# A change to a kernel

A Trainium2 kernel in raw Bass. Each change is traced through the code before it is run; then its result is given, and at the end why.

## The inputs

From the reference program:

~~~python
D_MODEL = 1024
BATCH = 1
SEQ = 512
DEPTH = 2
HEAD_DIM = 64
NSA_HEADS = 8
NSA_KV_HEADS = 2
NSA_WIDTH = NSA_HEADS * HEAD_DIM
NSA_KV_WIDTH = NSA_KV_HEADS * HEAD_DIM
CMP_BLOCK = 32
CMP_STRIDE = 16
CMP_HIDDEN = 256
SEL_BLOCK = 64
SEL_TOPK = 16
WINDOW = 512
NSA_Q_BLOCK = 64
DIFF_HEADS = 4
DIFF_QK_WIDTH = 2 * DIFF_HEADS * HEAD_DIM
DIFF_V_WIDTH = DIFF_HEADS * 2 * HEAD_DIM
DIFF_Q_BLOCK = 128
D_FF = -(-8 * D_MODEL // (3 * 256)) * 256
ROPE_THETA = 500000.0
ROPE_FRACTION = 4
ALPHA = (2 * DEPTH) ** 0.25
BETA = (8 * DEPTH) ** -0.25
EPS = 1e-5
NEG_INF = -1e30
FORCE_SCORE = 1e9
IN_SIZES = (NSA_WIDTH, NSA_KV_WIDTH, NSA_KV_WIDTH, NSA_KV_WIDTH, NSA_KV_WIDTH,
            NSA_KV_WIDTH, NSA_KV_WIDTH, NSA_HEADS * 3,
            DIFF_QK_WIDTH, DIFF_QK_WIDTH, DIFF_V_WIDTH, 2 * D_MODEL)
IN_COLS = sum(IN_SIZES)
kernel_name = "hybrid_nsa_diffattn_deepnorm_adaln"
_drawn_inputs = setup_inputs
def setup_inputs(seed: int = 0) -> dict:
    key = jax.random.key(seed)
    ks = jax.random.split(key, 24)
    nrm = lambda k, shape, s: jax.random.normal(k, shape, jnp.float32) * s
    L = DEPTH
    return {
        "x": nrm(ks[0], (BATCH, SEQ, D_MODEL), 1.0),
        "c": nrm(ks[1], (BATCH, D_MODEL), 1.0),
        "w_ada": nrm(ks[2], (L, D_MODEL, 6 * D_MODEL), 0.1 * D_MODEL ** -0.5),
        "b_ada": nrm(ks[3], (L, 6 * D_MODEL), 0.01),
        "w_in": nrm(ks[4], (L, D_MODEL, IN_COLS), D_MODEL ** -0.5),
        "cmp_pe_k": nrm(ks[5], (L, CMP_BLOCK, HEAD_DIM), 0.1),
        "cmp_w1_k": nrm(ks[6], (L, CMP_BLOCK * HEAD_DIM, CMP_HIDDEN), (CMP_BLOCK * HEAD_DIM) ** -0.5),
        "cmp_w2_k": nrm(ks[7], (L, CMP_HIDDEN, HEAD_DIM), CMP_HIDDEN ** -0.5),
        "cmp_pe_v": nrm(ks[8], (L, CMP_BLOCK, HEAD_DIM), 0.1),
        "cmp_w1_v": nrm(ks[9], (L, CMP_BLOCK * HEAD_DIM, CMP_HIDDEN), (CMP_BLOCK * HEAD_DIM) ** -0.5),
        "cmp_w2_v": nrm(ks[10], (L, CMP_HIDDEN, HEAD_DIM), CMP_HIDDEN ** -0.5),
        "diff_lambda": nrm(ks[11], (L, 4, HEAD_DIM), 0.1),
        "diff_norm_g": 1.0 + nrm(ks[12], (L, 2 * HEAD_DIM), 0.02),
        "w_branch_nsa": nrm(ks[13], (L, NSA_WIDTH, D_MODEL), BETA * NSA_WIDTH ** -0.5),
        "w_branch_diff": nrm(ks[14], (L, DIFF_V_WIDTH, D_MODEL), BETA * DIFF_V_WIDTH ** -0.5),
        "w_out": nrm(ks[15], (L, D_MODEL, D_MODEL), BETA * D_MODEL ** -0.5),
        "ln1_g": 1.0 + nrm(ks[16], (L, D_MODEL), 0.02),
        "ln1_b": nrm(ks[17], (L, D_MODEL), 0.01),
        "w_ffn_in": nrm(ks[18], (L, D_MODEL, 2 * D_FF), D_MODEL ** -0.5),
        "w_ffn_out": nrm(ks[19], (L, D_FF, D_MODEL), BETA * D_FF ** -0.5),
        "ln2_g": 1.0 + nrm(ks[20], (L, D_MODEL), 0.02),
        "ln2_b": nrm(ks[21], (L, D_MODEL), 0.01),
    }
def setup_inputs(seed=0):
    import zlib
    import numpy as np
    out = dict(_drawn_inputs(seed))
    spreads = {}
    factors = {'b_ada': 5.884,
     'cmp_pe_k': 8.0,
     'cmp_w1_k': 8.0,
     'cmp_w2_k': 7.938,
     'cmp_pe_v': 8.0,
     'cmp_w1_v': 3.2,
     'diff_lambda': 4.672,
     'diff_norm_g': 28.269,
     'ln1_b': 3.658,
     'ln2_b': 3.727}
    for name, (base, spread) in spreads.items():
        noise = np.random.default_rng([zlib.crc32(name.encode()), seed]).standard_normal(out[name].shape)
        drawn = base * np.exp(spread * noise) if base else spread * noise
        out[name] = __import__('jax').numpy.asarray(drawn.astype(out[name].dtype))
    for name, factor in factors.items():
        out[name] = (out[name] * factor).astype(out[name].dtype)
    return out
~~~

## The kernel

This version passes the check below. Parts that the changes do not touch are left out, as marked.

~~~python
import math
from contextlib import ExitStack
import numpy as np
import concourse.bass as bass
from concourse import mybir
D_MODEL, SEQ, DEPTH = 1024, 512, 2
HEAD_DIM, NSA_HEADS, DIFF_HEADS = 64, 8, 4
NSA_WIDTH, NSA_KV_WIDTH = 512, 128
CMP_BLOCK, CMP_STRIDE, CMP_HIDDEN = 32, 16, 256
D_FF = -(-8 * D_MODEL // (3 * 256)) * 256
ROPE_THETA, ROPE_FRACTION = 500000.0, 4
ALPHA = (2 * DEPTH) ** 0.25
# ... lines 13 to 17 left out
LAMBDA_INIT = [0.8 - 0.6 * math.exp(-0.3 * l) for l in range(DEPTH)]
P = 128
TT = SEQ // P
KD = D_MODEL // P
KF = D_FF // P
NC = (SEQ - CMP_BLOCK) // CMP_STRIDE + 1
NCP = 32
KJ = CMP_BLOCK * HEAD_DIM // P
V_ADA, V_LN1G, V_LN1B, V_LN2G, V_LN2B, V_NORM, V_PEK, V_PEV, V_ROWS = 0, 48, 56, 64, 72, 80, 81, 97, 113
C_COS, C_SIN, C_ID, C_ANY, C_LAM = 0, 512, 1024, 1152, 1154
C_MASKS = C_LAM + DEPTH
# ... lines 29 to 59 left out
NQ = 3
SLOT = KD * P
def ready_counts():
    total, out = [0] * NS, []
    for g in range(DEPTH * len(JOBS)):
# ... lines 65 to 71 left out
    return (f"fo{int(name[2:]) // FO_PARTS}" if name[:2] == "fo"
            else f"yd{name[2:]}" if name[:2] == "br" else name)
# ... lines 74 to 81 stand in the diff
        return (last - first) * (VSG_WIDTH if name in VSG else VD_WIDTH)
# ... lines 83 to 89 stand in the diff
        if reader(job) == name:
            nl, ni = divmod(l * len(SPLIT) + i + NQ - 1, len(SPLIT))
            if nl < DEPTH and SPLIT[ni] not in FIRST_SPLIT + FOURTH_SPLIT and (nl, SPLIT[ni]) not in FIRST_LAYER_SPLIT:
                out.append((nl, SPLIT[ni]))
    return out
RAW = ["ksl", "kwn"] + [f"{a}{i}" for a in ("kd", "qd") for i in range(4)]
ROPE = ["ksl", "kwn"] + [f"{a}{i}" for a in ("qn", "kd", "qd") for i in range(4)]
# ... lines 97 to 116 left out
ADA_GROUPS = [(0, j) for j in range(2, 6)] + [(l, j) for l in range(1, DEPTH) for j in range(6)]
# ... lines 118 to 123 left out
FIRST = ("kc", "vc", "ksl")
PAIRS = KD // 2
ROW_LOADS, VEC_LOADS = 8 * DEPTH, 4 * DEPTH
NA = 2
# ... lines 128 to 135 left out
def build(nc, x, w_ada, b_ada, c, w_in, pe_k, w1_k, w2_k, pe_v, w1_v, w2_v, lam, norm_g,
          w_bn, w_bd, w_o, ln1_g, ln1_b, w_f1, w_f2, ln2_g, ln2_b, consts, out):
    fp32, fp32r, bf16 = mybir.dt.float32, mybir.dt.float32r, mybir.dt.bfloat16
    ALU, ACT, AX = mybir.AluOpType, mybir.ActivationFunctionType, mybir.AxisListType
    ctx = ExitStack()
    with ctx:
        def sb(name, shape, dt=fp32):
            return ctx.enter_context(nc.sbuf_tensor(name, shape, dt))
        def sem(name):
            return ctx.enter_context(nc.semaphore(name))
# ... lines 146 to 152 left out
        def at(name, first, n, dt=fp32):
            return nc.alloc_sbuf_tensor_at(name, [P, n, SEQ], dt, offset=arena_at + 4 * SEQ * first)
# ... lines 155 to 180 left out
        u_hi = at("u_hi", 46, KD, fp32r)
        u_lo = at("u_lo", 46 + KD, KD, fp32r)
        mix_hi = at("mix_hi", 20, KD, fp32r)
        mix_lo = at("mix_lo", 20 + KD, KD, fp32r)
        squares_of = at("squares0", 20, KD), at("squares1", 46, KD)
# ... lines 186 to 192 stand in the diff
        ada_acc3 = at("ada_acc3", 44, 2)[:, :, :].rearrange("p a n -> p (a n)")
        ada_first = [at(f"ada_first{j}", first, KD) for j, first in enumerate((0, 8, 36, 16))]
        probs = probs_all[:, :, :].rearrange("p (r h) k -> p r h k", r=2)
        probsT = probsT_all[:, :, :].rearrange("p (r h) k -> p r h k", r=2)
        k_dup = k_dup_all[:, :, :].rearrange("p (b g) t -> p b g t", b=2)
        vd_tok = vd_all[:, :, :]
        v_tok = v_all[:, :, :].rearrange("p a (i n) -> p (a i) n", n=256)
        kc2 = kc2_all[:, :, :].rearrange("p (w g) t -> p w g t", w=2)
        flat = flat_all[:, :, :].rearrange("p (w a) (b n) -> p w (a b) n", w=2, n=2 * NCP)
# ... lines 202 to 206 left out
        lam_in = lam_in_all[:, 0, :].rearrange("p (l a d) -> p l a d", l=DEPTH, a=4)
# ... lines 208 to 216 left out
        raw = sb("raw", [P, 2, SEQ])
        t1 = sb("t1", [P, SEQ])[:, :]
# ... lines 219 to 221 left out
        v_cmp = sb("v_cmp", [P, 2, 256])
# ... lines 223 to 226 left out
        d_mix = sb("d_mix", [P, 2])
        d_sq = sb("d_sq", [P, TT * 4])
        sil = raw[:, :, :]
        cst = sb("cst", [P, C_MASKS])
        cos, sin, ident = cst[:, C_COS:C_COS + SEQ], cst[:, C_SIN:C_SIN + SEQ], cst[:, C_ID:C_ID + P]
        ident_b = sb("ident_b", [P, P], bf16)
        mask_b = sb("mask_b", [P, P + TT * P], bf16)
# ... lines 234 to 237 left out
        vec = sb("vec", [P, DEPTH, V_ROWS])
        lam_s = sb("lam_s", [P, DEPTH, 2])
        neg_lam = sb("neg_lam", [P, DEPTH])
        norm_s = sb("norm_s", [P, DEPTH])
        w2k = sb("w2k", [P, DEPTH, 2, 2, HEAD_DIM])
        w2v = sb("w2v", [P, DEPTH, 2, HEAD_DIM])
        c_silu = sb("c_silu", [P, KD])
        ada_acc = sb("ada_acc", [P, D_MODEL])
        ada = sb("ada", [P, DEPTH, 48])
        gate1 = sb("gate1", [P, DEPTH, 2, KD])
        mul_u = sb("mul_u", [P, 2, KD])
# ... lines 249 to 253 left out
        banks = ctx.enter_context(nc.psum_tensor("banks", [P, 8, SEQ], fp32))
# ... lines 255 to 259 left out
        rows_ps, cols_ps = banks[:, 6, :], banks[:, 7, :]
# ... lines 261 to 266 left out
        const_in = sem("const_in")
        x_in = [sem(f"x_in{j}") for j in range(PAIRS)]
        vec_in = sem("vec_in")
# ... lines 270 to 274 left out
        first_in = [sem(f"first_in{k}") for k in range(KD)]
        rows_summed = sem("rows_summed")
        rows_saved = sem("rows_saved")
        cols_turned = sem("cols_turned")
        pair_ready = sem("pair_ready")
        ada_ready = [sem(f"ada_ready{s}") for s in range(NA)]
        ada_added = sem("ada_added")
        ada_summed = sem("ada_summed")
        ada_saved = sem("ada_saved")
# ... lines 284 to 289 stand in the diff
        x_turned = sem("x_turned")
        x_saved = sem("x_saved")
# ... lines 292 to 305 left out
        u_high = sem("u_high")
        u_raw = sem("u_raw")
        mix_high = sem("mix_high")
        mix_ready = sem("mix_ready")
        merged_sum = sem("merged_sum")
        merged_high = sem("merged_high")
# ... lines 312 to 317 stand in the diff
        max_done = sem("max_done")
        exp_done = sem("exp_done")
# ... lines 320 to 386 left out
        def token_bank(i):
            return banks[:, 4 + i, :]
# ... lines 389 to 392 left out
        def cols(w, lo, hi):
            return w[:, lo:hi].rearrange("(k p) n -> p k n", p=P)
        def weights_in(eng, l, name):
            g = l * len(JOBS) + JOB_AT[name]
            eng.wait_ge(slot_ready[g % NS], READY[g])
# ... lines 398 to 404 stand in the diff
        def _(sp):
            def wait_read(l, name):
                sp.wait_ge(split_lo, split_job(l, name) + 1)
            def load_w1(l, n):
                if n == 0 and l == 0:
                    sp.wait_ge(x_turned, KD)
# ... lines 411 to 417 stand in the diff
                src = (w1_k, w1_v)[w][l, W1_ROWS * part:W1_ROWS * (part + 1), :]
                sp.dma_start(w1[:, w, 4 * part:4 * part + 4, :], src.rearrange("(j p) n -> p j n", p=P))\
                    .then_inc(w1_in, 16)
            def load(l, name):
# ... lines 422 to 426 left out
                if name in TOKEN_ROWS:
# ... lines 428 to 430 left out
                    for lo, hi in ([(IN_AT["vsl"], IN_AT["kwn"]), (IN_AT["vwn"], IN_AT["q_d"])] if name in VSG
                                   else [(IN_AT["v_d"], IN_AT["g_m"])]):
                        src = w_in[l, first * P:last * P, lo:hi].rearrange("(k p) n -> p k n", p=P)
                        sp.dma_start(dst[:, :, at:at + hi - lo], src).then_inc(slot_ready[s], 16)
# ... lines 435 to 451 left out
                for src in srcs:
                    n = src.shape[1]
                    dst = slot[:, k * P:(k + n) * P].rearrange("p (k n) -> p k n", n=P)
                    sp.dma_start(dst, src).then_inc(slot_ready[s], 16)
                    k += n
            def load_pair(j):
                part = slice(2 * P * j, 2 * P * (j + 1))
                sp.dma_start(x_tok[:, :, part], x[0, :, part].rearrange("(i p) n -> p i n", p=P)).then_inc(x_in[j], 16)
                for half in range(2):
                    rows = w_ada[0, 4 * P * half:4 * P * (half + 1), :]
                    for a in range(2):
                        src = rows[:, D_MODEL * a + 2 * P * j:D_MODEL * a + 2 * P * (j + 1)]
                        sp.dma_start(ada_first[j][:, 4 * half:4 * half + 4, 2 * P * a:2 * P * (a + 1)],
                                     src.rearrange("(k p) n -> p k n", p=P)).then_inc(first_in[2 * j + half], 16)
            sp.dma_start(c_rows[0:KD], c[0].rearrange("(k p) -> k p", p=P)).then_inc(c_loaded, 16)
            sp.dma_start(c_rows[KD:3 * KD], b_ada[0, 0:2 * D_MODEL].rearrange("(k p) -> k p", p=P)).then_inc(c_loaded, 16)
            sp.dma_start(cst[:, C_ID:C_MASKS], consts[:, C_ID:C_MASKS]).then_inc(ident_in, 16)
            load_pair(0)
            sp.wait_ge(first_in[0], 32)
            load(0, JOBS[0])
            load(0, JOBS[1])
            sp.wait_ge(first_in[1], 32)
            load_pair(1)
            load(0, JOBS[2])
            sp.wait_ge(first_in[2], 32)
            load_pair(2)
            sp.wait_ge(first_in[4], 32)
            load_pair(3)
            load(0, JOBS[3])
            sp.dma_start(cst[:, 0:C_ID], consts[:, 0:C_ID]).then_inc(const_in, 16)
            sp.dma_start(mask_in[:, :, :].rearrange("p a n -> p (a n)")[:, 0:P + TT * P],
                         consts[:, C_MASKS:C_COLS]).then_inc(const_in, 16)
# ... lines 484 to 489 left out
            for i in range(TT - 1):
                sp.wait_ge(out_dve, i + 1)
                sp.dma_start(out[0, i * P:(i + 1) * P, :], x_tok[:, i, :]).then_inc(stored, 16)
            for half in range(2):
                cut = slice(SEQ * half, SEQ * (half + 1))
                sp.wait_ge(out_dve, TT + half)
                sp.dma_start(out[0, (TT - 1) * P:TT * P, cut], x_tok[:, TT - 1, cut]).then_inc(stored, 16)
            sp.wait_ge(stored, 16 * (TT + 1))
        @block.gpsimd
        def _(pool):
            def load_slices(first, last):
                for n in range(first, last):
                    (l, j), k = ADA_GROUPS[n // KD], n % KD
                    if n >= NA:
                        pool.wait_ge(ada_added, n - NA + 1)
                    pool.dma_start(ada_ring[:, n % NA, :],
                                   w_ada[l, k * P:(k + 1) * P, j * D_MODEL:(j + 1) * D_MODEL])\
                        .then_inc(ada_ready[n % NA], 16)
            for l in range(DEPTH):
                for at, src in ((V_ADA, b_ada[l].rearrange("(m p) -> m p", p=P)),
                                (V_LN1G, ln1_g[l].rearrange("(m p) -> m p", p=P)),
                                (V_LN1B, ln1_b[l].rearrange("(m p) -> m p", p=P)),
                                (V_LN2G, ln2_g[l].rearrange("(m p) -> m p", p=P)),
                                (V_LN2B, ln2_b[l].rearrange("(m p) -> m p", p=P)),
                                (V_NORM, norm_g[l:l + 1, :]),
# ... lines 515 to 522 stand in the diff
        @block.scalar
        def _(act):
            count = [0]
            def link(ins):
                count[0] += 1
                ins.then_inc(act_chain, 1)
                act.wait_ge(act_chain, count[0])
            act.wait_ge(c_turned, 1)
# ... lines 531 to 547 stand in the diff
                        wait_tokens(act, ll, SPLIT[before])
                    elif part is None or part == FO_PARTS - 1:
                        wait_done(act, ll, reader(SPLIT[before]))
                    else:
                        act.wait_ge(part_read, (ll * KD + m) * (FO_PARTS - 1) + part + 1)
                nc.scalar.activation(split_slot(l, name)[0], src, ACT.Copy).then_inc(split_hi, 1)
            def prepare_behind(l, name):
                for job in prepared_at(l, name):
                    prepare(*job)
            def sub_layer_input(n, m, src, scale, bias):
                nc.scalar.activation(u_hi[:, m, :], src, ACT.Identity, bias=bias, scale=scale).then_inc(u_high, 1)
                if n * KD + m >= 2:
                    act.wait_ge(u_ready, n * KD + m - 1)
                nc.scalar.activation(raw[:, m % 2, :], src, ACT.Identity, bias=bias, scale=scale)\
                    .then_inc(u_raw, 1)
            for j in range(PAIRS):
                act.wait_ge(rows_summed, j + 1)
                nc.scalar.activation(first_rows, rows_ps, ACT.Copy).then_inc(rows_saved, 1)
                if j < 2:
                    prepare(0, ("kc", "ksl")[j])
# ... lines 568 to 577 stand in the diff
                wait_done(act, l, name)
                nc.scalar.activation(dst, bank_of(l, name), ACT.Copy, scale=scale)\
                    .then_inc(saved(l, name), 1)
            def save_raw(l, name, r, scale=1.0):
                prepare_behind(l, name)
                if r == 0:
                    act.wait_ge(u_ready, (2 * l + 1) * KD)
                elif r >= 2:
                    act.wait_ge(rope_done, l * 14 + ROPE.index(RAW[r - 2]) + 1)
                wait_done(act, l, name)
                nc.scalar.activation(raw[:, r % 2, :], bank_of(l, name), ACT.Copy, scale=scale)\
# ... lines 589 to 593 left out
            def layernorm(l, which):
# ... lines 595 to 611 left out
                nc.scalar.activation(ln_s[:, 2, :], ln_s[:, 2, :], ACT.Sqrt, bias=eps[:, :]).then_inc(std_ready, 1)
# ... lines 613 to 615 left out
                for m in range(0 if last else KD):
# ... lines 617 to 619 left out
                    sub_layer_input(n + 1, m, res[:, m, :], mul_u[:, w, m:m + 1], add_u[:, w, m:m + 1])
                if not last:
                    prepare(l + which, FOURTH_SPLIT[which])
            def residual(which, m):
                nc.scalar.activation(res[:, m, :], res[:, m, :], ACT.Identity, bias=add_r[:, which, m:m + 1],
                                     scale=mul_r[:, which, m:m + 1]).then_inc(res_ready, 1)
# ... lines 626 to 633 stand in the diff
                    nc.scalar.activation(kc2[0:64, 0, g, :], src, ACT.Copy)
# ... lines 635 to 643 stand in the diff
                    save_raw(l, name, r)
                if l == 0:
                    prepare(0, "vsg2")
                    prepare(0, "qn0")
                for name in VSG:
                    prepare_behind(l, name)
                for i in range(TT):
                    act.wait_ge(token_done, 2 * TT * l + i + 1)
                    nc.scalar.activation(gates[:, i, :, :].rearrange("p h b -> p (h b)"),
                                         token_bank(i)[:, 256:VSG_WIDTH], ACT.Copy)
                    nc.scalar.activation(v_tok[:, i, :], token_bank(i)[:, 0:256], ACT.Copy).then_inc(v_saved, 1)
                for i in range(4):
                    save(l, f"qn{i}", q_raw[:, i, :], HEAD_DIM ** -0.5)
                    if l:
                        residual(1, i)
                    if i == 1:
# ... lines 660 to 665 stand in the diff
                for r, name in enumerate(RAW[2:], 2):
                    save_raw(l, name, r, HEAD_DIM ** -0.5 if name[:2] == "qd" else 1.0)
                    if l and name[:2] == "kd":
# ... lines 669 to 674 stand in the diff
                        s = score_step(l, t)
                        N = (i + 1) * P
                        act.wait_ge(max_done, s + 1)
                        if kind == "cmp":
                            nc.scalar.activation(probs[:, s % 2, 0, 0:256], probs[:, s % 2, 0, 0:256],
                                                 ACT.Exp).then_inc(exp_done, 1)
# ... lines 681 to 713 left out
                nc.scalar.activation(d_sq[:, :], d_sq[:, :], ACT.Sqrt, bias=eps[:, :],
                                     scale=1.0 / (2 * HEAD_DIM)).then_inc(dstd_ready, 1)
# ... lines 716 to 719 left out
                def split_mixer(src, first):
                    for c in range(4):
                        nc.scalar.activation(mix_hi[:, first + c, :], src[:, c, :], ACT.Copy).then_inc(mix_high, 1)
# ... lines 723 to 745 left out
                for f in range(KF):
# ... lines 747 to 757 left out
                    nc.scalar.activation(h_hi[:, f, :], h_raw[:, f, :], ACT.Copy).then_inc(h_high, 1)
# ... lines 759 to 762 left out
        def _(dve):
            V = nc.vector
            count = [0]
            def link(ins):
                count[0] += 1
                ins.then_inc(dve_chain, 1)
                dve.wait_ge(dve_chain, count[0])
            def prepare(l, name):
                n = split_job(l, name)
                src = weights_in(dve, l, name)
                hi, lo = split_slot(l, name)
                dve.wait_ge(split_hi, n + 1)
                V.tensor_tensor(lo, src, hi.bitcast(fp32), ALU.subtract).then_inc(split_lo, 1)
            def prepare_behind(l, name):
                for job in prepared_at(l, name):
                    prepare(*job)
# ... lines 779 to 782 left out
            V.tensor_copy(vec[:, 0, 0:2 * KD], banks[:, 3, KD:3 * KD]).then_inc(vec_saved, 1)
# ... lines 784 to 787 left out
            def first_pair(j):
                at = ada[:, 0, 0:2 * KD].rearrange("p (a k) -> p a k", a=2)[:, :, 2 * j:2 * j + 2]
                bias = vec[:, 0, 0:2 * KD].rearrange("p (a k) -> p a k", a=2)[:, :, 2 * j:2 * j + 2]
# ... lines 791 to 794 left out
                V.tensor_scalar(mul_u[:, 0, 2 * j:2 * j + 2], ada[:, 0, KD + 2 * j:KD + 2 * j + 2], 1.0, None, ALU.add)\
                    .then_inc(pair_ready, 1)
            def add_ada(g, k):
                n = g * KD + k
                acc, w, c_k = ada_sum(g), ada_ring[:, n % NA, :], c_silu[:, k:k + 1]
                dve.wait_ge(ada_ready[n % NA], 16 * (n // NA + 1))
                if k == 0:
                    V.tensor_scalar(acc, w, c_k, None, ALU.mult).then_inc(ada_added, 1)
                else:
                    dve.wait_ge(ada_added, n)
                    V.scalar_tensor_tensor(acc, w, c_k, acc, ALU.mult, ALU.add).then_inc(ada_added, 1)
            def add_ada_ffn(n):
                add_ada(ADA_FFN + n // KD, n % KD)
            def save_ada(g):
# ... lines 809 to 819 left out
                V.memset(d_mix[:, 0:1], 0.0).then_inc(ada_saved, 1)
# ... lines 821 to 824 left out
            def fold(l, at_g, at_b, scale1, shift, to_u, to_r, signal):
# ... lines 826 to 831 left out
                V.memset(d_mix[:, 0:1], 0.0).then_inc(signal, 1)
            def rope(l, r, src, outs_of):
# ... lines 834 to 840 left out
                V.memset(d_mix[:, 1:2], 0.0).then_inc(rope_done, 1)
            def layernorm(l, which):
# ... lines 843 to 851 left out
                for m in range(KD):
# ... lines 853 to 858 left out
                    V.scalar_tensor_tensor(res[:, m, :], bank_of(l, names[m]), gate1[:, l, which, m:m + 1],
                                           res[:, m, :], ALU.mult, ALU.add).then_inc(saved(l, names[m]), 1)
# ... lines 861 to 878 left out
                    elif 2 <= m < KD - 1:
                        wait_saved(dve, l, names[m])
                        ins = V.tensor_tensor(t2, t2, res[:, m, :], ALU.add)
# ... lines 882 to 901 left out
                V.tensor_tensor(var_s, square_col, square_s, ALU.subtract).then_inc(var_ready, 1)
                dve.wait_ge(std_ready, n + 1)
                V.reciprocal(rstd_s, var_s).then_inc(rstd_saved, 1)
                for m in range(KD + 1):
                    if m < KD:
# ... lines 907 to 911 left out
                        V.tensor_tensor(res[:, m, :], res[:, m, :], rstd_ps, ALU.mult).then_inc(normed, 1)
# ... lines 913 to 917 left out
            def prepare_half(l, name, half):
                n, part = split_job(l, name), slice(half * SLOT // 2, (half + 1) * SLOT // 2)
                src = weights_in(dve, l, name)
                hi, lo = split_slot(l, name)
# ... lines 922 to 924 left out
            def normalize_out(n, mean_s, square_s, var_s, rstd_s):
# ... lines 926 to 939 left out
                V.tensor_tensor(var_s, out_var, square_s, ALU.subtract).then_inc(var_ready, 1)
# ... lines 941 to 953 left out
            def sub_layer_low(n, m):
                dve.wait_ge(u_high, n * KD + m + 1)
                dve.wait_ge(u_raw, n * KD + m + 1)
                V.tensor_tensor(u_lo[:, m, :], raw[:, m % 2, :], u_hi[:, m, :].bitcast(fp32), ALU.subtract)\
                    .then_inc(u_ready, 1)
            for j in range(PAIRS):
                save_x(2 * j)
                save_x(2 * j + 1)
# ... lines 962 to 990 stand in the diff
                V.tensor_tensor(mix_lo[:, k, :], src, mix_hi[:, k, :].bitcast(fp32), ALU.subtract)\
                    .then_inc(mix_ready, 1)
            def merged_low(l, m):
                dve.wait_ge(merged_high, l * KD + m + 1)
# ... lines 995 to 1041 stand in the diff
                    rope(l, 2 + i, q_raw[:, i, :], [(q_rot[:, i, :], slice(0, P))])
                    if l == 0:
                        add_ada(0, i)
                def save_hidden():
# ... lines 1046 to 1048 left out
                    for m in range(2):
                        last = V.tensor_copy(
                            hid_rep[:, m],
                            src[:, m, 1, :].rearrange("p (g n) -> p g n", g=2).unsqueeze(2)
                            .to_broadcast([P, 2, 4, NCP]))
# ... lines 1054 to 1059 stand in the diff
                            last = V.tensor_copy(
                                v_cmp[32 * r:32 * r + 32, g, 64 * r:64 * r + 64],
                                bank_of(l, "kv2")[32 * r:32 * r + 32, 64 + 64 * g:128 + 64 * g])
                    last.then_inc(saved(l, "kv2"), 1)
                for a, first, dst in (("kd", 6, kdT), ("qd", 10, qdT)):
                    for i in range(4):
                        prepare_behind(l, f"{a}{i}")
                        wait_saved(dve, l, f"{a}{i}")
                        rope(l, first + i, raw[:, RAW.index(f"{a}{i}") % 2, :], [(dst[:, i, :], slice(0, P))])
# ... lines 1069 to 1082 left out
                def mix(t):
                    if t:
# ... lines 1085 to 1088 left out
                        if kind == "cmp":
# ... lines 1090 to 1096 left out
                            V.tensor_tensor(p_all, p_all, coef[:, 0, :].unsqueeze(2).to_broadcast([P, 8, NCP]),
                                            ALU.mult).then_inc(mix_done, 1)
# ... lines 1099 to 1122 left out
                def maximum(t):
                    if t < STEPS:
# ... lines 1125 to 1142 left out
                        else:
                            V.tensor_reduce(neg_max[:, s % 2, 0:2 * E].rearrange("p (h e) -> p h e", h=2),
                                            scores[:, 0:2, 0:E * N].rearrange("p h (e n) -> p h e n", e=E),
                                            AX.X, ALU.max, negate=True).then_inc(max_done, 1)
# ... lines 1147 to 1157 left out
                def save_diff(i):
# ... lines 1159 to 1162 left out
                    link(V.tensor_tensor(od, diff_ps.rearrange("p (h e) -> p h e", h=4),
                                         d_rs[:, 0, :].unsqueeze(2).to_broadcast([P, 4, P]), ALU.mult))
                    V.memset(d_mix[:, 1:2], 0.0).then_inc(out_saved, 1)
                def square_diff(i):
                    sq, od = t2.rearrange("p (h e) -> p h e", h=4), q_raw[:, :, i * P:(i + 1) * P]
                    link(V.tensor_tensor(sq, od, od, ALU.mult))
                    ins = V.tensor_reduce(d_sq[:, 4 * i:4 * i + 4], sq, AX.X, ALU.add)
                    if i == TT - 1:
                        ins.then_inc(dsq_ready, 1)
                    else:
                        link(ins)
                for t in range(STEPS):
# ... lines 1175 to 1180 stand in the diff
                    if SEQUENCE[t][0] and SEQUENCE[t][1] == DIFF_SAVE:
                        save_diff(SEQUENCE[t][0] - 1)
                    elif SEQUENCE[t][0] and SEQUENCE[t][1] == DIFF_SQUARE:
# ... lines 1184 to 1193 left out
                for i in range(TT):
                    od = q_raw[:, :, i * P:(i + 1) * P]
                    V.tensor_tensor(od, od, d_sq[:, 4 * i:4 * i + 4].unsqueeze(2).to_broadcast([P, 4, P]),
                                    ALU.mult).then_inc(dnorm_ready, 1)
# ... lines 1198 to 1201 left out
                for i in range(TT):
                    dve.wait_ge(turn_done, turn_step(l, STEPS + i) + 1)
                    V.tensor_scalar(q_raw[:, :, i * P:(i + 1) * P],
                                    turned[:, i % 2, :].rearrange("p (h t) -> p h t", h=4),
                                    norm_s[:, l:l + 1], None, ALU.mult).then_inc(turn_dve, 1)
# ... lines 1207 to 1211 left out
                for m in range(KD):
# ... lines 1213 to 1217 left out
                    V.tensor_tensor(t1, bank_of(l, f"yn{m}"), gm(m), ALU.mult).then_inc(saved(l, f"yn{m}"), 1)
# ... lines 1219 to 1223 left out
                    V.tensor_tensor(merged_raw[:, m, :], t1, t2, ALU.add).then_inc(merged_sum, 1)
# ... lines 1225 to 1232 left out
                for f in range(KF + 1):
# ... lines 1234 to 1243 left out
                    if f:
                        dve.wait_ge(h_high, l * KF + f)
                        V.tensor_tensor(h_lo[:, f - 1, :], h_raw[:, f - 1, :],
                                        h_hi[:, f - 1, :].bitcast(fp32), ALU.subtract).then_inc(h_ready, 1)
# ... lines 1248 to 1252 left out
        def _(pe):
            M = nc.tensor.matmul
# ... lines 1255 to 1260 left out
            def turn_x(k):
                pe.wait_ge(x_in[k // 2], 16)
                if k >= 3:
                    pe.wait_ge(u_ready, k - 2)
                elif k == 1:
                    pe.wait_ge(vec_saved, 1)
                for i in range(TT):
                    last = nc.tensor.transpose(banks[:, 2 + k % 3, i * P:(i + 1) * P],
                                               x_tok[:, i, k * P:(k + 1) * P], ident)
                last.then_inc(x_turned, 1)
            def sum_rows(j, half):
                pe.wait_ge(first_in[2 * j + half], 32)
                if j and not half:
                    pe.wait_ge(rows_saved, j)
                for g in range(4):
                    k = 4 * half + g
                    last = M(rows_ps[32 * g:32 * g + 32, :], c_pad[:, k, :], ada_first[j][:, k, :],
                             start=half == 0, stop=half == 1)
                if half:
                    last.then_inc(rows_summed, 1)
            def turn_columns(j):
                pe.wait_ge(rows_saved, j + 1)
                for m in range(4):
                    last = nc.tensor.transpose(cols_ps[:, P * m:P * (m + 1)], first_rows[:, P * m:P * (m + 1)], ident)
                last.then_inc(cols_turned, 1)
            def first_products(name, k):
                pe.wait_ge(u_ready, k + 1)
                if k == 0:
                    take_split(0, name)
                last = product(bank_of(0, name), split_slot(0, name), (u_hi, u_lo), k, k, k == 0, k == KD - 1)
                if k == KD - 1:
                    done(0, name, last)
            pe.wait_ge(c_loaded, 32)
            nc.tensor.transpose(banks[:, 3, 0:3 * KD], c_rows, ident[0:3 * KD, 0:3 * KD]).then_inc(c_turned, 1)
# ... lines 1295 to 1327 left out
            def block_mean(l, which):
                wait_saved(pe, l, ("wo0", "fo0")[which])
                M(shift_ps, ones[:, :], res[:, 0, :], start=True, stop=True).then_inc(shift_done, 1)
# ... lines 1331 to 1341 left out
            def project_first(l, names, src, high, ready, count):
                out = [take_bank(l, name) for name in names]
                sh, sl = src
                for k in range(KD):
                    block = slice(k * P, (k + 1) * P)
                    pe.wait_ge(high, count + k + 1)
                    if k == KD - 1:
                        for j, (name, bank) in enumerate(zip(names, out)):
# ... lines 1350 to 1352 left out
                            if j == 0:
                                pe.wait_ge(ready, count + k + 1)
# ... lines 1355 to 1511 left out
            def mean_and_variance(l, which):
# ... lines 1513 to 1567 left out
                nc.tensor.transpose(mean_turned, ln_rows[:, 0, :], ident).then_inc(mean_col_turned, 1)
                pe.wait_ge(square_rows_saved, n + 1)
                nc.tensor.transpose(square_turned, ln_rows[:, 1, :], ident).then_inc(square_col_turned, 1)
                pe.wait_ge(mean_saved, n + 1)
                spread(mean_ps, 0).then_inc(mean_spread, 1)
                keep_busy(2)
# ... lines 1574 to 1598 stand in the diff
                if l:
                    project_first(l, FIRST, (u_hi, u_lo), u_high, u_ready, 2 * l * KD)
                project(l, "kwn")
                wait_saved(pe, l, "ksl")
# ... lines 1603 to 1606 left out
                for name in [f"{a}{i}" for a in ("kd", "qd") for i in range(4)]:
                    project(l, name)
                    if name == "kd0":
                        turn_hidden(l)
                    elif name == "kd1":
# ... lines 1612 to 1617 stand in the diff
                for t in range(STEPS + 2):
                    if t < STEPS:
# ... lines 1620 to 1727 left out
~~~

## The check

Each version is built for the chip and then run in the instruction-level simulator with its race detector on. The run must end, and the outputs must be finite and agree with the reference within bounds. A version can fail by a data race, a semaphore race, a deadlock, NaN or inf, wrong values, a read of memory that it has not written, or a refusal by the build. The simulator fills memory that was never written with NaN and refuses most reads of bytes that still belong to an earlier tile.

## Change 1, to the kernel above

~~~diff
--- before.py
+++ after.py
@@ -74,8 +74,8 @@
 def blocks_of(name):
     part = int(name[2:]) % FO_PARTS if name[:2] == "fo" else None
     return KD if part is None else FO_AT[part + 1] - FO_AT[part]
-def is_fourth(l, name):
-    return name == FOURTH_SPLIT[0] or (name == FOURTH_SPLIT[1] and l > 0)
+def is_fourth(name):
+    return name in FOURTH_SPLIT
 def width_of(name):
     if name in TOKEN_ROWS:
         first, last = TOKEN_ROWS[name]
@@ -83,7 +83,7 @@
     return blocks_of(name) * P
 FIRST_SPLIT = ("fa1", "ksl")
 FOURTH_SPLIT = ("fb1", "kwn")
-FIRST_LAYER_SPLIT = [(0, name) for name in ("kwn", "vsg0", "vsg1", "vsg2", "qn0")]
+FIRST_LAYER_SPLIT = [(0, name) for name in ("kwn", "vsg0", "vsg1", "vsg2", "qn0")] + [(1, "vsg0")]
 def prepared_at(l, name):
     out = []
     for i, job in enumerate(SPLIT):
@@ -186,7 +186,7 @@
         x_all = at("x_tok", 28, KD)
         mask_in = at("mask_in", 24, 2)
         vec_in_all = at("vec_rows", 26, 1)
-        lam_in_all = at("lam_in", 27, 1)
+        lam_in_all = at("lam_in", 15, 1)
         out_add_all = at("out_add", 54, 2)
         out_mul_all = at("out_mul", 56, 2)
         c_in_all = at("c_in", 44, 1)
@@ -284,6 +284,9 @@
         setup_done = sem("setup_done")
         vec_turned = sem("vec_turned")
         vec_saved = sem("vec_saved")
+        vec_ready = sem("vec_ready")
+        v_clear = sem("v_clear")
+        k_spread = sem("k_spread")
         c_ready = sem("c_ready")
         lam_summed = sem("lam_summed")
         lam_exp = sem("lam_exp")
@@ -312,6 +315,7 @@
         h_high = sem("h_high")
         h_ready = sem("h_ready")
         kc2_ready = sem("kc2_ready")
+        vc2_ready = sem("vc2_ready")
         flat_ready = sem("flat_ready")
         rope_done = sem("rope_done")
         scored = sem("scored")
@@ -398,7 +402,7 @@
             return ring[:, g % NS, 0:width_of(name)]
         def split_slot(l, name):
             n, size = split_job(l, name), width_of(name)
-            if is_fourth(l, name):
+            if is_fourth(name):
                 return fourth_hi[:, 0:size], fourth_lo[:, 0:size]
             return w_hi[:, n % NQ, 0:size], w_lo[:, n % NQ, 0:size]
         @block.sync
@@ -411,7 +415,6 @@
                     sp.wait_ge(rows_summed, PAIRS)
                     sp.wait_ge(vec_turned, DEPTH)
                     sp.wait_ge(setup_done, 1)
-                    sp.wait_ge(lam_summed, 1)
                 elif n == 0:
                     wait_done(sp, l - 1, f"fo{KD - 1}")
                 w, part = n % 2, n // 2
@@ -515,8 +518,43 @@
                                 (V_PEK, pe_k[l].rearrange("(j c) d -> j (c d)", c=2)),
                                 (V_PEV, pe_v[l].rearrange("(j c) d -> j (c d)", c=2))):
                     pool.dma_start(vec_rows[at:at + src.shape[0], l, :], src).then_inc(rows_in, 16)
+            def load_small():
+                for l in range(DEPTH):
+                    pool.dma_start(lam_in[:, l], lam[l].partition_broadcast(P)).then_inc(vec_in, 16)
+                    for d in range(2):
+                        pool.dma_start(w2k[:, l, :, d, :], w2_k[l].rearrange("(m p) d -> p m d", p=P))\
+                            .then_inc(vec_in, 16)
+                    pool.dma_start(w2v[:, l], w2_v[l].rearrange("(m p) d -> p m d", p=P)).then_inc(vec_in, 16)
+            def build_flat(l, w):
+                at = (V_PEK, V_PEV)[w]
+                nc.gpsimd.memset(flat[:, w].rearrange("p j (g n) -> p j g n", g=2)[:, :, :, NC:NCP], 0.0)
+                for g in range(2):
+                    for hi in range(2):
+                        src = kc2[:, w, g, 16 * hi:16 * hi + 16 * NC]\
+                            .rearrange("p (n j) -> p j n", j=16)[:, 0:16:2, :]
+                        pe = vec[:, l, at + 8 * hi:at + 8 * hi + 8].unsqueeze(2).to_broadcast([P, 8, NC])
+                        last = nc.gpsimd.tensor_tensor(flat[:, w, 8 * hi:8 * hi + 8, NCP * g:NCP * g + NC],
+                                                       src, pe, ALU.add)
+                last.then_inc(flat_ready, 1)
+            def build_flats(l):
+                pool.wait_ge(vec_ready, l + 1)
+                pool.wait_ge(vc2_ready, l + 1)
+                build_flat(l, 1)
+                pool.wait_ge(kc2_ready, l + 1)
+                build_flat(l, 0)
+            nc.gpsimd.memset(v_cmp[:, :, :], 0.0).then_inc(v_clear, 1)
+            pool.wait_ge(rows_summed, 2)
+            pool.wait_ge(first_in[2 * PAIRS - 1], 32)
+            load_small()
+            pool.wait_ge(const_in, 32)
+            nc.gpsimd.tensor_copy(ident_b[:, :], ident)
+            nc.gpsimd.tensor_copy(mask_b[:, :], mask_in[:, :, :].rearrange("p a n -> p (a n)")[:, 0:P + TT * P])\
+                .then_inc(setup_done, 1)
             pool.wait_ge(part1, 1)
-            load_slices(0, len(ADA_GROUPS) * KD)
+            load_slices(0, NA)
+            build_flats(0)
+            load_slices(NA, len(ADA_GROUPS) * KD)
+            build_flats(1)
             wait_done(pool, DEPTH - 1, f"fb{KF - 1}")
             pool.dma_start(out_mul, ln2_g[DEPTH - 1].partition_broadcast(P)).then_inc(norm_in, 16)
             pool.dma_start(out_add, ln2_b[DEPTH - 1].partition_broadcast(P)).then_inc(norm_in, 16)
@@ -531,17 +569,10 @@
             nc.scalar.activation(c_silu[:, :], banks[:, 3, 0:KD], ACT.Silu)
             act.wait_ge(pad_clear, 1)
             nc.scalar.activation(c_pad[:, :, 0], banks[:, 3, 0:KD], ACT.Silu).then_inc(c_ready, 1)
-            def load_small():
-                for l in range(DEPTH):
-                    act.dma_start(lam_in[:, l], lam[l].partition_broadcast(P)).then_inc(vec_in, 16)
-                    for d in range(2):
-                        act.dma_start(w2k[:, l, :, d, :], w2_k[l].rearrange("(m p) d -> p m d", p=P))\
-                            .then_inc(vec_in, 16)
-                    act.dma_start(w2v[:, l], w2_v[l].rearrange("(m p) d -> p m d", p=P)).then_inc(vec_in, 16)
             def prepare(l, name):
                 n = split_job(l, name)
                 src = weights_in(act, l, name)
-                if n >= NQ and not is_fourth(l, name):
+                if n >= NQ and not is_fourth(name):
                     ll, before = divmod(n - NQ, len(SPLIT))
                     m, part = divmod(int(SPLIT[before][2:]), FO_PARTS) if SPLIT[before][:2] == "fo" else (0, None)
                     if SPLIT[before] in TOKEN_ROWS:
@@ -568,10 +599,12 @@
                 act.wait_ge(pair_ready, j + 1)
                 for k in (2 * j, 2 * j + 1):
                     act.wait_ge(x_saved, k + 1)
-                    sub_layer_input(0, k, banks[:, 2 + k % 3, :], mul_u[:, 0, k:k + 1], ada[:, 0, k:k + 1])
+                    if k % 2:
+                        act.wait_ge(u_raw, k)
+                    nc.scalar.activation(u_hi[:, k, :], banks[:, 2 + k % 3, :], ACT.Identity,
+                                         bias=ada[:, 0, k:k + 1], scale=mul_u[:, 0, k:k + 1]).then_inc(u_high, 1)
                 if j == 0:
                     prepare(0, "vc")
-                    load_small()
             prepare(0, "kwn")
             def save(l, name, dst, scale=1.0):
                 prepare_behind(l, name)
@@ -626,8 +659,7 @@
             for l in range(DEPTH):
                 wait_done(act, l, "kc")
                 nc.scalar.activation(cmp_raw[:, 0, :], bank_of(l, "kc"), ACT.Copy).then_inc(saved(l, "kc"), 1)
-                if l == 0:
-                    prepare(0, "vsg0")
+                prepare(l, "vsg0")
                 wait_saved(act, l, "kc")
                 for g in range(2):
                     src = cmp_raw[64 * g:64 * g + 64, 0, :]
@@ -635,9 +667,6 @@
                     last = nc.scalar.activation(kc2[64:128, 0, g, 0:SEQ - 1], src[:, 1:SEQ], ACT.Copy)
                 last.then_inc(kc2_ready, 1)
                 prepare_behind(l, "vc")
-                if l == 0:
-                    act.wait_ge(lam_summed, 1)
-                    nc.scalar.activation(lam_s[:, :, :], lam_s[:, :, :], ACT.Exp).then_inc(lam_exp, 1)
                 for r, name in enumerate(RAW[:2]):
                     if l == 0 and name == "kwn":
                         prepare(0, "vsg1")
@@ -660,6 +689,13 @@
                         act.wait_ge(v_saved, TT * (l + 1))
                         nc.scalar.activation(gates[:, :, :, :], gates[:, :, :, :], ACT.Sigmoid)\
                             .then_inc(gates_ready, 1)
+                    elif i >= 2:
+                        r = i - 2
+                        act.wait_ge(rope_done, 14 * l + r + 1)
+                        for g in range(2):
+                            last = nc.scalar.activation(k_dup[64 - 64 * g:128 - 64 * g, r, g, :],
+                                                        k_dup[64 * g:64 * g + 64, r, g, :], ACT.Copy)
+                        last.then_inc(k_spread, 1)
                 wait_done(act, l, "hid")
                 nc.scalar.activation(hid_tok, bank_of(l, "hid")[:, 0:CMP_HIDDEN], ACT.Gelu_apprx_tanh)\
                     .then_inc(saved(l, "hid"), 1)
@@ -669,6 +705,9 @@
                         residual(1, r + 2)
                 for name in VD:
                     prepare_behind(l, name)
+                if l == 0:
+                    act.wait_ge(lam_summed, 1)
+                    nc.scalar.activation(lam_s[:, :, :], lam_s[:, :, :], ACT.Exp).then_inc(lam_exp, 1)
                 for t in range(STEPS + 1):
                     if t < STEPS:
                         i, j, kind, parts = SEQUENCE[t]
@@ -962,29 +1001,36 @@
                 first_pair(j)
                 if j < 2:
                     prepare(0, ("kc", "ksl")[j])
+                dve.wait_ge(pair_ready, j + 1)
+                for k in (2 * j + 1, 2 * j):
+                    if k == 2 * j:
+                        dve.wait_ge(u_high, k + 1)
+                    V.tensor_scalar(raw[:, k % 2, :], banks[:, 2 + k % 3, :], mul_u[:, 0, k:k + 1],
+                                    ada[:, 0, k:k + 1], ALU.mult, ALU.add).then_inc(u_raw, 1)
+                dve.wait_ge(u_raw, 2 * j + 2)
                 sub_layer_low(0, 2 * j)
                 sub_layer_low(0, 2 * j + 1)
                 if j == 0:
                     prepare(0, "vc")
             prepare(0, "kwn")
-            V.memset(v_cmp[:, :, :], 0.0)
-            prepare(0, "vsg0")
             V.memset(d_mix[:, 0:1], 0.0).then_inc(part1, 1)
             for l in range(DEPTH):
                 dve.wait_ge(vec_turned, l + 1)
                 link(V.tensor_copy(vec[:, l, :], banks[:, 2 + l, 0:V_ROWS]))
                 V.tensor_scalar(norm_s[:, l:l + 1], vec[:, l, V_NORM:V_NORM + 1],
-                                1.0 - LAMBDA_INIT[l], None, ALU.mult)
+                                1.0 - LAMBDA_INIT[l], None, ALU.mult).then_inc(vec_ready, 1)
+            def sum_lambda():
+                dve.wait_ge(vec_in, 16 * VEC_LOADS)
+                lam_v = lam_in.rearrange("p l (a b) d -> p l a b d", b=2)
+                for l in range(DEPTH):
+                    link(V.tensor_tensor(lam_v[:, l, :, 0, :], lam_v[:, l, :, 0, :], lam_v[:, l, :, 1, :], ALU.mult))
+                    link(V.tensor_reduce(lam_s[:, l, :], lam_v[:, l, :, 0, :], AX.X, ALU.add))
+                V.memset(d_mix[:, 0:1], 0.0).then_inc(lam_summed, 1)
+            def spread_lambda():
+                dve.wait_ge(lam_exp, 1)
+                link(V.tensor_tensor(neg_lam[:, :], lam_s[:, :, 1], lam_s[:, :, 0], ALU.subtract))
+                link(V.tensor_tensor(neg_lam[:, :], neg_lam[:, :], cst[:, C_LAM:C_LAM + DEPTH], ALU.subtract))
             dve.wait_ge(const_in, 32)
-            V.tensor_copy(ident_b[:, :], ident)
-            V.tensor_copy(mask_b[:, :], mask_in[:, :, :].rearrange("p a n -> p (a n)")[:, 0:P + TT * P])\
-                .then_inc(setup_done, 1)
-            dve.wait_ge(vec_in, 16 * VEC_LOADS)
-            lam_v = lam_in.rearrange("p l (a b) d -> p l a b d", b=2)
-            for l in range(DEPTH):
-                link(V.tensor_tensor(lam_v[:, l, :, 0, :], lam_v[:, l, :, 0, :], lam_v[:, l, :, 1, :], ALU.mult))
-                link(V.tensor_reduce(lam_s[:, l, :], lam_v[:, l, :, 0, :], AX.X, ALU.add))
-            V.memset(t1[:, 0:1], 0.0).then_inc(lam_summed, 1)
             def mix_low(l, k):
                 dve.wait_ge(mix_high, l * KD + k + 1)
                 src = q_rot[:, k, :] if k < 4 else q_raw[:, k - 4, :]
@@ -995,47 +1041,29 @@
                 V.tensor_tensor(merged_lo[:, m, :], merged_raw[:, m, :], merged_hi[:, m, :].bitcast(fp32),
                                 ALU.subtract).then_inc(merged, 1)
             for l in range(DEPTH):
-                def build_flat(w):
-                    at = (V_PEK, V_PEV)[w]
-                    V.memset(flat[:, w].rearrange("p j (g n) -> p j g n", g=2)[:, :, :, NC:NCP], 0.0)
-                    for g in range(2):
-                        for hi in range(2):
-                            src = kc2[:, w, g, 16 * hi:16 * hi + 16 * NC]\
-                                .rearrange("p (n j) -> p j n", j=16)[:, 0:16:2, :]
-                            pe = vec[:, l, at + 8 * hi:at + 8 * hi + 8].unsqueeze(2).to_broadcast([P, 8, NC])
-                            last = V.tensor_tensor(flat[:, w, 8 * hi:8 * hi + 8, NCP * g:NCP * g + NC],
-                                                   src, pe, ALU.add)
-                    last.then_inc(flat_ready, 1)
                 wait_done(dve, l, "vc")
                 V.tensor_copy(cmp_raw[:, 1, :], bank_of(l, "vc")).then_inc(saved(l, "vc"), 1)
-                prepare_behind(l, "vc")
+                prepare(l, "vsg0")
                 wait_saved(dve, l, "vc")
                 for g in range(2):
                     src = cmp_raw[64 * g:64 * g + 64, 1, :]
                     V.tensor_copy(kc2[0:64, 1, g, :], src)
                     last = V.tensor_copy(kc2[64:128, 1, g, 0:SEQ - 1], src[:, 1:SEQ])
-                link(last)
-                build_flat(1)
+                last.then_inc(vc2_ready, 1)
                 if l == 0:
                     prepare(0, "vsg1")
-                dve.wait_ge(kc2_ready, l + 1)
-                build_flat(0)
-                if l == 0:
                     prepare(0, "vsg2")
-                if l == 0:
-                    dve.wait_ge(lam_exp, 1)
-                    link(V.tensor_tensor(neg_lam[:, :], lam_s[:, :, 1], lam_s[:, :, 0], ALU.subtract))
-                    link(V.tensor_tensor(neg_lam[:, :], neg_lam[:, :], cst[:, C_LAM:C_LAM + DEPTH], ALU.subtract))
                 for r, name in enumerate(("ksl", "kwn")):
                     prepare_behind(l, name)
                     if l == 0 and name == "kwn":
                         prepare(0, "qn0")
                     wait_saved(dve, l, name)
                     rope(l, r, raw[:, r % 2, :],
-                         [(k_dup[64 * h:64 * h + 64, r, g, :], slice(64 * g, 64 * g + 64))
-                          for g in range(2) for h in range(2)])
+                         [(k_dup[64 * g:64 * g + 64, r, g, :], slice(64 * g, 64 * g + 64)) for g in range(2)])
                 for name in VSG:
                     prepare_behind(l, name)
+                if l == 0:
+                    sum_lambda()
                 for i in range(4):
                     prepare_behind(l, f"qn{i}")
                     wait_saved(dve, l, f"qn{i}")
@@ -1054,6 +1082,8 @@
                     last.then_inc(saved(l, "hidT"), 1)
                 def save_compressed():
                     wait_done(dve, l, "kv2")
+                    if l == 0:
+                        dve.wait_ge(v_clear, 1)
                     V.tensor_copy(k_cmpT[:, :], bank_of(l, "kv2")[:, 0:2 * NCP])
                     for g in range(2):
                         for r in range(4):
@@ -1175,6 +1205,8 @@
                     mix(t)
                     maximum(t)
                     copy_turned(t)
+                    if l == 0 and t == 2:
+                        spread_lambda()
                     for m, k in (gate_units(t - 2) if t >= 2 else ()):
                         if k == 0:
                             prepare_behind(l, f"gm{m}")
@@ -1574,25 +1606,50 @@
                 pe.wait_ge(rstd_saved, n + 1)
                 spread(rstd_ps, 3).then_inc(rstd_spread, 1)
                 keep_busy(7)
-            for j in range(PAIRS):
-                turn_x(2 * j)
-                if j != 1:
-                    sum_rows(j, 0)
-                for name in FIRST[:2] if j else ():
-                    first_products(name, 2 * j - 2)
-                if j == 1:
-                    sum_rows(j, 0)
-                turn_x(2 * j + 1)
-                sum_rows(j, 1)
-                if j:
-                    first_products(FIRST[0], 2 * j - 1)
-                turn_columns(j)
-                if j:
-                    first_products(FIRST[1], 2 * j - 1)
-                for k in {2: range(4), 3: (4, 5)}.get(j, ()):
-                    first_products(FIRST[2], k)
+            def keep_warm(j, count):
+                pe.wait_ge(pair_ready, j + 1)
+                for n in range(count):
+                    M(cols_ps, u_hi[:, 0, 0:P], u_hi[:, 1, :], start=True, stop=True)
+            turn_x(0)
+            sum_rows(0, 0)
+            turn_x(1)
+            sum_rows(0, 1)
+            turn_columns(0)
+            turn_x(2)
+            first_products("kc", 0)
+            first_products("kc", 1)
+            sum_rows(1, 0)
+            turn_x(3)
+            first_products("vc", 0)
+            sum_rows(1, 1)
+            first_products("vc", 1)
+            turn_columns(1)
+            keep_warm(1, 4)
+            turn_x(4)
+            first_products("ksl", 0)
+            first_products("ksl", 1)
+            first_products("kc", 2)
+            first_products("vc", 2)
+            sum_rows(2, 0)
+            turn_x(5)
+            first_products("ksl", 2)
+            first_products("kc", 3)
+            sum_rows(2, 1)
+            first_products("vc", 3)
+            turn_columns(2)
+            first_products("ksl", 3)
+            turn_x(6)
+            first_products("kc", 4)
+            sum_rows(3, 0)
+            turn_x(7)
+            first_products("vc", 4)
+            sum_rows(3, 1)
+            first_products("ksl", 4)
+            turn_columns(3)
             for name in FIRST:
-                for k in (KD - 2, KD - 1):
+                first_products(name, 5)
+            for k in (KD - 2, KD - 1):
+                for name in FIRST:
                     first_products(name, k)
             turn_vectors()
             for l in range(DEPTH):
@@ -1612,6 +1669,7 @@
                         compressed(l)
                 tokens(l, VD, VD_WIDTH)
                 pe.wait_ge(rope_done, 14 * (l + 1))
+                pe.wait_ge(k_spread, 2 * (l + 1))
                 wait_saved(pe, l, "kv2")
                 pe.wait_ge(ada_saved, 1 if l == 0 else len(ADA_GROUPS))
                 pe.wait_ge(setup_done, 1)
~~~

### Trace

1. The hunks in order.
- `is_fourth` drops `l`: layer 0's `kwn` now uses `fourth_hi/lo`.
- `FIRST_LAYER_SPLIT` gains `(1, "vsg0")`.
- `lam_in` moves from arena row 27 to row 15.
- New semaphores: `vec_ready`, `v_clear`, `k_spread`, `vc2_ready`.
- `load_w1` loses `sp.wait_ge(lam_summed, 1)`.
- GpSimd takes `load_small`, `build_flat`, the `v_cmp` memset and the `ident_b`/`mask_b` copies, and splits `load_slices`.
- ScalarE's first loop writes only `u_hi` from `banks[:, 2 + k % 3]`, waiting on `u_raw`.
- ScalarE: `prepare(l, "vsg0")` in both layers, a new `k_dup` copy, the `lam_s` Exp moved later.
- VectorE writes `raw` from the same banks and increments `u_raw`.
- VectorE: lambda work moved, `vc2_ready`, a narrower `rope` output, a wait on `v_clear`.
- TensorE: start order unrolled, `keep_warm` on `cols_ps`, a wait on `k_spread`.

2. First loop, banks 2 to 4. Can ScalarE and VectorE read one bank together? The Trainium skill, "PSUM — Partial Sum Buffer", states that two engines reading one bank and quadrant collide. VectorE takes the odd k first, then the even k after `dve.wait_ge(u_high, k + 1)`. ScalarE takes the even k first, then the odd k after `act.wait_ge(u_raw, k)`.
- j=0: VectorE reads bank 3 (k=1), `u_raw`=1; ScalarE reads bank 3 at `u_raw>=1`. ScalarE reads bank 2, `u_high`=1; VectorE then reads bank 2, `u_raw`=2.
- j=1: k=3 is bank 2, `u_raw` 3, ScalarE waits for 3. k=2 is bank 4, VectorE waits `u_high>=3`.
- j=3: k=7 is bank 3, `u_raw` 7, ScalarE waits for 7. k=6 is bank 2.
Both semaphores have one incrementing engine in this phase. The totals stay at 8, so later counts `n * KD + m + 1` hold.

3. Bank reuse. `turn_x(k)` for k>=3 waits `u_ready >= k - 2`. `turn_x(3)` rewrites bank 2: `u_ready`=1 follows `dve.wait_ge(u_raw, 2)` and `u_high>=1`, covering both reads of k=0. `turn_x(4)` rewrites bank 3 at `u_ready>=2`, which needs `u_high>=2`. `turn_x(7)` waits for 5, covering k=4 in bank 3. No overwrite is early.

4. Reuse of `raw`. At j=1 VectorE writes `raw[:, 1]` right after `dve.wait_ge(pair_ready, 2)`; its earlier reader is `sub_layer_low(0, 1)` on VectorE. `pair_ready`=2 is raised by a later VectorE instruction in `first_pair(1)`, and the engine's queue is strict FIFO. The read of `raw` follows `dve.wait_ge(u_raw, 2 * j + 2)`; `mul_u` is covered by `pair_ready`. These close.

5. Progress at the start. `first_pair(j)` needs `cols_turned`, which needs `rows_saved`, which ScalarE raises at the head of trip j. Before `sum_rows(1, 1)` TensorE needs `u_ready>=2` and the `vc` split, made at the end of j=0 on both engines. `first_products("ksl", 0)` follows `turn_columns(1)`; both engines prepare `ksl` in j=1. `kc` k=2 and 3 need only j=1's `u_ready`. `kc` k=4 comes after `turn_columns(2)`. `turn_x(7)` needs `u_ready>=5`, from j=2. No cycle appears.

6. `keep_warm(1, 4)` writes bank 7 with `start=True` after `pair_ready>=2`. Does VectorE still read `cols_ps`? That increment is the last instruction of `first_pair(1)`; the lines reading `cols_ps` are left out. Operands `u_hi[:, 0]`, `u_hi[:, 1]` were covered by `u_ready>=2`. The output is 128 by 512 fp32, one bank. The accumulating banks of `kc`, `vc`, `ksl` come from `bank_of`, which is left out.

7. `lam_in` at row 15. `ada_first[1]` is `at(..., 8, KD)`, rows 8 to 15, so the two share row 15. `load_small` follows `pool.wait_ge(rows_summed, 2)`, raised by `sum_rows(1, 1)`, the last reader of `ada_first[1]`. That closes the overwrite. `sum_lambda` now reads row 15 after the layer 0 ropes of `ksl`, `kwn`. Which other tensors lie on row 15 is in lines left out. The wait removed from `load_w1` guarded row 27, which `lam_in` has left.

8. `vec_in`. Four DMAs per layer, eight in all, 128; `sum_lambda` waits `16 * VEC_LOADS` = 128, the full count. Are `w2k`, `w2v` still ordered before TensorE's `compressed(0)`? `sum_lambda` precedes VectorE's `qn` ropes and `save_hidden`, whose `hidT` signal comes later on the same queue; the TensorE wait is left out.

9. `setup_done` on GpSimd. `const_in>=32` covers `mask_in`. `ident` arrives on `ident_in`, and GpSimd prints no wait on it. It waits `rows_summed>=2` from TensorE, which used `ident` in earlier transposes; TensorE's own wait is left out. Operands are all SBUF. The increment sits on the second copy, and both span all partitions.

10. `build_flats`. `vec_ready` sits on the `norm_s` instruction after the linked copy of `vec[:, l]`. `vc2_ready` and `kc2_ready` cover `kc2`. The memset writes columns 31 of each group of 32 and the adds write 0 to 30 and 32 to 62, so the writes are disjoint. The order w=1 then w=0 keeps the `flat_ready` counts. For layer 1, `vc2_ready>=2` comes from the point on VectorE where the old build stood, so earlier readers of `flat` are ordered as before.

11. Progress on GpSimd. `load_slices(0, 2)` needs no wait. `build_flats(0)` needs no `ada_added`; VectorE's first `add_ada` comes in the `qn` loop, after `vc2_ready`. `build_flats(1)` follows slice 79, which waits `ada_added>=78`. TensorE waits `ada_saved >= len(ADA_GROUPS)` in layer 1 after `tokens(l, VD, ...)`. If any of the first 78 `add_ada` fell after layer 1's `hid`, a cycle would form; the placement is left out, though `add_ada_ffn` and layer 1's need of its modulation at its start point to layer 0.

12. `k_dup` copy. For r=0,1 ScalarE waits `rope_done >= 14*l + r + 1`. g=0 copies partitions 0-63 to 64-127, g=1 the reverse, in different `g` slices, matching what `rope` now writes. `k_spread` reaches 2, then 4, as TensorE waits. Of ScalarE, VectorE's two ropes need only its earlier `save_raw` and prepares, in layer 0 up to `qn0`'s.

13. Split order. `split_hi` and `split_lo` count in `SPLIT` order. Both engines now prepare `vsg0` at the layer head. VectorE loses `prepare_behind(l, "vc")` while ScalarE keeps it. With NQ-1=2, `kc` yields `ksl` (excluded), `vc` yields the job two on, `kwn` by the preparation order, excluded; `ksl` yielded `(1, "vsg0")`, now excluded. The list is empty on both engines. `vsg0` waits for the job three back, `vc` if `kwn` is counted; ScalarE waits for `vc` done, which TensorE reaches unaided.

14. `(0, "kwn")` in the fourth slot skips the slot wait. Where `fourth_hi/lo` lie is left out; whether they alias start-up buffers the printed lines cannot show. The next split put in the fourth slot, `fb1`, follows layernorm 0.

15. Lambda. `lam_exp` follows `lam_summed`; `spread_lambda` runs at t=2 after `mix(2)`. Whether `mix(0..2)` reads `neg_lam` depends on `SEQUENCE`, left out. `v_clear` orders the `v_cmp` memset before the copies.

16. Weighing. No printed line yields a certain fault. Possible ones rest on unseen lines: the home of the fourth slot, row 15's other tenants, the `raw` reuse as the detector sees it, early use of `neg_lam`. The riskiest new access is the shared read of banks 2 to 4, closed by `act.wait_ge(u_raw, k)` and `dve.wait_ge(u_high, k + 1)`. The forecast is a pass, with a data race as the likeliest alternative.

Verdict before the run: it passes the check (chance of passing: 57 in 100).

### Result

The version passed the check. It also gave the right result on a Trainium2 chip.

## Why change 1 passed

A near version failed with a data race:

~~~text
PsumBankConflict: PSUM bank conflict (core 0): Activation READ(banks) and the earlier DVE READ(banks) both use PSUM bank 2, partitions 0-31, and nothing orders them: the earlier instruction is DVE instruction #11 and engine Activation is only synchronized with DVE instructions through #9.
[cut]
~~~

From that version to this one:

~~~diff
--- before.py
+++ after.py
@@ -600,4 +600,6 @@
                 for k in (2 * j, 2 * j + 1):
                     act.wait_ge(x_saved, k + 1)
+                    if k % 2:
+                        act.wait_ge(u_raw, k)
                     nc.scalar.activation(u_hi[:, k, :], banks[:, 2 + k % 3, :], ACT.Identity,
                                          bias=ada[:, 0, k:k + 1], scale=mul_u[:, 0, k:k + 1]).then_inc(u_high, 1)
@@ -1001,8 +1003,12 @@
                     prepare(0, ("kc", "ksl")[j])
                 dve.wait_ge(pair_ready, j + 1)
-                for k in (2 * j, 2 * j + 1):
+                for k in (2 * j + 1, 2 * j):
+                    if k == 2 * j:
+                        dve.wait_ge(u_high, k + 1)
                     V.tensor_scalar(raw[:, k % 2, :], banks[:, 2 + k % 3, :], mul_u[:, 0, k:k + 1],
                                     ada[:, 0, k:k + 1], ALU.mult, ALU.add).then_inc(u_raw, 1)
-                    sub_layer_low(0, k)
+                dve.wait_ge(u_raw, 2 * j + 2)
+                sub_layer_low(0, 2 * j)
+                sub_layer_low(0, 2 * j + 1)
                 if j == 0:
                     prepare(0, "vc")
~~~

The change adds a VectorE read of `banks[:, 2 + k % 3, :]` beside ScalarE's: VectorE writes `raw` from it while ScalarE writes `u_hi`. The Trainium skill, "PSUM — Partial Sum Buffer", states the deciding rule: two engines on one bank and quadrant at once collide, reads against reads included.

The engines take each pair in opposite order. ScalarE reads even k first; VectorE follows after `dve.wait_ge(u_high, k + 1)`. VectorE reads odd k first; ScalarE follows after `act.wait_ge(u_raw, k)`. For j=0 to 3 the waits are `u_high` 1, 3, 5, 7 and `u_raw` 1, 3, 5, 7, each met by the other engine's read of that bank. Because of the reversed order, `u_raw` = 2j+1 marks the odd buffer, so `sub_layer_low`'s own wait `n * KD + m + 1` no longer names its buffer; `dve.wait_ge(u_raw, 2 * j + 2)` covers both.

The near version had neither wait and both engines began with k=2j. Its message names an Activation read and an earlier DVE read of bank 2 with nothing ordering them, likely the two k=0 reads. The old kernel had no such pair of reads, because ScalarE alone made both `u_hi` and `raw` from the bank. Message and skill page agree.

The trace in hindsight. The forecast was right, by the real cause. Step 2 decided it: its banks (3, 2, 2, 4, 3, 2) and counts recount correctly, and step 16 named both closing waits. Steps 6, 7, 8, 9, 11, 14 and 15 rested on left-out lines; step 13 inferred the `SPLIT` order from the preparation calls; step 4 leaned on VectorE queue order for the reuse of `raw`. The simulator pass settles, for the check, the fourth slot's home, row 15's other tenants, the `raw` reuse, the early `neg_lam` doubt and the possible GpSimd cycle. The chip run gave right values, which does not prove every ordering.

To carry over. When a change adds a second engine as reader of a PSUM bank, check that a semaphore orders each pair of reads per bank, since reads collide with reads. Where the loop order is reversed to stagger them, recount which buffer each semaphore value then marks.
